# A change to a kernel

A Trainium2 kernel in raw Bass. Each change is traced through the code before it is run; then its result is given, and at the end why.

## The inputs

From the reference program:

~~~python
D_MODEL = 2048
BATCH = 1
SEQ = 512
DEPTH = 1
CHUNK = 64
D_MIX = D_MODEL
ATTN_WIDTH = D_MIX // 2
SSD_WIDTH = D_MIX - ATTN_WIDTH
ATTN_HEAD_DIM = 128
ATTN_Q_HEADS = ATTN_WIDTH // ATTN_HEAD_DIM
ATTN_KV_HEADS = 2
ROPE_THETA = 500000.0
ROPE_PARTIAL_DIV = 4
IDX_HEADS = 16
IDX_HEAD_DIM = 64
IDX_TOPK_MAX = 256
Q_BLOCK = 128
SSD_HEAD_DIM = 64
SSD_HEADS = SSD_WIDTH // SSD_HEAD_DIM
SSD_GROUPS = 4
SSD_HEADS_PER_GROUP = SSD_HEADS // SSD_GROUPS
SSD_STATE = 128
SSD_CONV = 4
SSD_CHUNK = CHUNK
SSD_XBC_WIDTH = SSD_WIDTH + 2 * SSD_GROUPS * SSD_STATE
DEEPNORM_ALPHA = (2.0 * DEPTH) ** 0.25
DEEPNORM_BETA = (8.0 * DEPTH) ** -0.25
LN_EPS = 1e-5
RMS_EPS = 1e-5
IN_WIDTHS = (
    ATTN_Q_HEADS * ATTN_HEAD_DIM,
    ATTN_KV_HEADS * ATTN_HEAD_DIM,
    ATTN_KV_HEADS * ATTN_HEAD_DIM,
    ATTN_WIDTH,
    IDX_HEADS * IDX_HEAD_DIM,
    IDX_HEAD_DIM,
    IDX_HEADS,
    SSD_WIDTH,
    SSD_XBC_WIDTH,
    SSD_HEADS,
)
IN_TOTAL = sum(IN_WIDTHS)
VALUE_COL = 2
def setup_inputs(seed=0):
    out = dict(first_inputs(seed))
    for name, value in second_inputs(seed + 1).items():
        if name != "x":
            out[name + "_2"] = value
    return out
def setup_inputs(seed=0):
    import zlib
    import numpy as np
    out = dict(_drawn_inputs(seed))
    spreads = {}
    factors = {'conv_b': 7.585,
     'ln_b': 3.834,
     'norm1_g_2': 5.291,
     'gm_norm_g_2': 8.0,
     'gm_bs_2': 4.269,
     'q_norm_g_2': 8.0,
     'k_norm_g_2': 8.0,
     'out_norm_g_2': 6.091,
     'norm2_g_2': 4.954,
     'b_group_2': 8.0,
     'b_route_2': 8.0}
    for name, (base, spread) in spreads.items():
        noise = np.random.default_rng([zlib.crc32(name.encode()), seed]).standard_normal(out[name].shape)
        drawn = base * np.exp(spread * noise) if base else spread * noise
        out[name] = __import__('jax').numpy.asarray(drawn.astype(out[name].dtype))
    for name, factor in factors.items():
        out[name] = (out[name] * factor).astype(out[name].dtype)
    return out
~~~

## The kernel

This version passes the check below. Parts that the changes do not touch are left out, as marked.

~~~python
import concourse.bass as bass
from concourse import mybir
from contextlib import ExitStack
import numpy as np
F32 = mybir.dt.float32
I32 = mybir.dt.int32
ALU = mybir.AluOpType
ACT = mybir.ActivationFunctionType
AX = mybir.AxisListType
P = 128
S = 512
D = 2048
TT = S // P
KD = D // P
BLK = 64
NE, NG, EPG, DE = 32, 4, 8, 256
NBLK = 48
QH, KVH, DH = 8, 2, 128
IH, ID = 16, 64
TOPK = 128
SG, SR, SP_ = 4, 4, 64
ALPHA = 2.0 ** 0.25
NEG = -1e30
OUT_OF_REACH = -3.3e38
TAKEN = -3.4e38
C_Q, C_K, C_ZA, C_QI, C_KI, C_Z, C_XBC, C_DT = 0, 1024, 1536, 2560, 3584, 3664, 4688, 6736
# ... lines 27 to 30 left out
    def rope(rot, theta=500000.0):
        half = rot // 2
        inv = np.float32(theta) ** (-np.arange(half, dtype=np.float32) * np.float32(2.0) / np.float32(rot))
        ang = (tok[:, :, None] * inv.astype(np.float32)[None, None, :]).astype(np.float32)
        c, s = np.cos(ang.astype(np.float64)), np.sin(ang.astype(np.float64))
        return (np.concatenate([c, c], -1).reshape(P, -1), np.concatenate([s, -s], -1).reshape(P, -1))
# ... lines 37 to 62 left out
CONST, COLS = host_constants()
class Steps:
    def __init__(self, eng, own):
        self.eng, self.own, self.n, self.last, self.counts = eng, own, 0, None, {}
    def do(self, ins, sem=None, value=None):
        if sem is None:
            self.n += 1
            ins.then_inc(self.own, 1)
            self.last = (self.own, self.n)
        else:
            if value is None:
                value = self.counts[sem.name] = self.counts.get(sem.name, 0) + 1
            ins.then_inc(sem, 1)
            self.last = (sem, value)
    def settle(self):
        self.eng.wait_ge(*self.last)
def program(nc, a, out):
    ctx = ExitStack()
    with ctx:
        def sb(name, shape, dt=F32):
            return ctx.enter_context(nc.sbuf_tensor(name, shape, dt))
        sems = {}
        def sem(name):
            if name not in sems:
                sems[name] = ctx.enter_context(nc.semaphore(name))
            return sems[name]
        RX = sb("RX", [P, 8192])
        RH = sb("RH", [P, 8192])
        RM = sb("RM", [P, 8192])
        RW = sb("RW", [P, 8192])
        RA = sb("RA", [P, 10240])
        RG = sb("RG", [P, 6144])
        cst = sb("cst", [P, CONST.shape[1]])
        C = {k: cst[:, i:j] for k, (i, j) in COLS.items()}
        ident = C["ident"]
        ps = [ctx.enter_context(nc.psum_tensor(f"bank{i}", [P, 512], F32)) for i in range(8)]
        X = RX[:, :].rearrange("p (k t) -> p k t", k=KD)
        H = RH[:, :].rearrange("p (t d) -> p t d", t=TT)
        Hx = RH[:, :].rearrange("p (t q k) -> p t k q", t=TT, k=KD)
        M = RM[:, :].rearrange("p (k t) -> p k t", k=KD)
        W = RW[:, :].rearrange("p (s k n) -> p s k n", s=4, k=4)
# ... lines 104 to 110 left out
        SL = RA[:, 2048:4096].rearrange("p (s t) -> p s t", s=4)
        CV = RA[:, 4096:5120].rearrange("p (s t) -> p s t", s=2)
        RAW = RA[:, 5120:7168].rearrange("p (s t) -> p s t", s=4)
# ... lines 114 to 121 left out
        Z = RM[:, 0:4096].rearrange("p (t e) -> p t e", t=TT)
# ... lines 123 to 126 left out
        V = RA[:, 1536:2560].rearrange("p (t e) -> p t e", t=TT)
        BIAS = [RA[:, 3072:3200], RA[:, 3200:3456], RA[:, 9216:9600], RA[:, 2560:3072]]
        R = [RA[:, b:b + 512] for b in (3584, 4096, 7680, 8192)]
        Pb = [x.rearrange("p (h n) -> p h n", h=4) for x in (RA[:, 4608:6656], RX[:, 2048:4096])]
        T = RA[:, 4608:6656].rearrange("p (t n) -> p t n", t=TT)
        PT = [x.rearrange("p (k n) -> p k n", k=4) for x in (RA[:, 6656:8704], RX[:, 4096:6144])]
        RT = RA[:, 6656:7680].rearrange("p (s n) -> p s n", s=2)
        TK = RA[:, 8704:9216].rearrange("p (t n) -> p t n", t=TT)
# ... lines 135 to 137 left out
        XN = RM[:, :].rearrange("p (t d) -> p t d", t=TT)
        XNx = RM[:, :].rearrange("p (t q k) -> p t k q", t=TT, k=KD)
        XNh = RM[:, :].rearrange("p (t h q j) -> p t h j q", t=TT, h=2, j=8)
        VA = RA[:, 0:2048].rearrange("p (t e) -> p t e", t=TT)
        UA = RA[:, 2048:4096].rearrange("p (t e) -> p t e", t=TT)
        T2 = RA[:, 4096:6144].rearrange("p (t e) -> p t e", t=TT)
        V2 = RA[:, 6144:8192].rearrange("p (t e) -> p t e", t=TT)
        SQ = RA[:, 8192:10240].rearrange("p (t e) -> p t e", t=TT)
        qT2 = RM[:, 0:2048].rearrange("p (h t) -> p h t", h=4)
        kT2 = RM[:, 2048:4096].rearrange("p (h t) -> p h t", h=4)
        Y = RM[:, 4096:8192].rearrange("p (t e) -> p t e", t=TT)
        yT = RX[:, 0:4096].rearrange("p (k t) -> p k t", k=8)
        off = [0, 512, 896, 1152]
        TRI = 1280
        SPall, ATall, EAall = ([RX[:, b + TRI * w:b + TRI * (w + 1)] for w in range(2)] for b in (0, 2 * TRI, 4 * TRI))
        def tri(part, j):
            return part[:, off[j]:off[j] + S - P * j]
        YSQ = RX[:, 4096:8192].rearrange("p (t e) -> p t e", t=TT)
# ... lines 156 to 170 left out
        SM = sb("SM", [P, TT, 96])
# ... lines 172 to 198 left out
        MV = sb("MV", [P, 6, KD])
# ... lines 200 to 208 left out
        WS = RG[:, 2560:3072].rearrange("p (g t) -> p g t", g=4)
        WR = RG[:, 3072:3648].rearrange("p (k e) -> p k e", k=KD)
        br = sb("br", [P, 36])
        L = RA[:, 6144:6288].rearrange("p (t e) -> p t e", t=TT)
# ... lines 213 to 227 left out
        EM = RA[:, 6768:6896].rearrange("p (t e) -> p t e", t=TT)
# ... lines 229 to 238 left out
        IDX = [sb(f"IDX{u}", [P, 1], I32) for u in range(2)]
        gates_d = nc.dram_tensor("gates_d", (2, D), F32, kind="Internal").ap()
        xn2_d = nc.dram_tensor("xn2_d", (S, D), F32, kind="Internal").ap()
        slot_d = nc.dram_tensor("slot_d", ((NBLK + 2) * BLK, 2), I32, kind="Internal").ap()
        ys_d = nc.dram_tensor("ys_d", (NBLK * BLK, D), F32, kind="Internal").ap()
# ... lines 244 to 266 left out
        def plan(key, b):
            use[key] = (b, times[b])
            times[b] += 1
        aux = [0]
        def plan_aux(key):
            plan(key, 4 + aux[0] % 4)
            aux[0] += 1
        def posts(c):
            kind = chunks[c][0]
            i = c - first[kind]
            if kind == "xbc":
                return [("T", c, j) for j in range(4)] if i < 3 else []
            if kind == "small":
                return [("T", c, 0)]
            if kind in ("q", "qi", "q2", "k2"):
                return [("T", c, j) for j in range(4)]
            if kind == "kv":
                return [("T", c, j) for j in range(2)]
            return []
        MODSUM = {3 * (v + 1): v for v in range(6)}
        STAGES = [list(range(0, 7)), list(range(7, 14)), list(range(14, 18)), list(range(18, 23)), list(range(23, 27))]
        CUM_AT = first["small"] + 1
        IX_AT = first["q"]
        IX = [(hd, i) for hd in range(IH) for i in range(1, TT)]
        GROUPS = [(i, g) for i in range(TT) for g in range(KVH)]
# ... lines 292 to 312 left out
                    plan(("G", i), i % 2)
                    plan(("AC", i), 2 + i % 2)
                    plan(("Y", i), 4 + i % 2)
                    if i < 12:
                        plan(("ST", i), 6 + i % 2)
                for ct in range(8):
                    plan_aux(("ZT", ct))
            if n == 1:
                for i in range(TT):
                    for g in range(KVH):
                        for r in range(4):
                            plan(("S", i, 4 * g + r), r)
                        for kb in range(i + 1):
                            plan(("PT", i, g, kb), 4 + kb % 3)
                        plan(("PV", i, g), 7)
            if n == 2:
                for kt in range(KD):
                    plan_aux(("hT", kt))
                plan_aux("wsT")
            if n == 3:
                for tt in range(TT):
                    plan_aux(("SPG", tt))
                for h in range(4):
                    for j in range(4):
                        plan(("Z", h, j), 4 * (h % 2) + j)
                    plan(("O", h), 4 * (h % 2) + 3)
                for ct in range(8):
                    plan_aux(("yT", ct))
            if n == 4:
                for kt in range(KD):
                    plan_aux(("h2T", kt))
                plan_aux("router")
                plan_aux("rank")
        bank_full = [sem(f"bank_full{i}") for i in range(8)]
        bank_free = [sem(f"bank_free{i}") for i in range(8)]
        def filled(eng, key):
            b, n = use[key]
            eng.wait_ge(bank_full[b], n + 1)
            return ps[b]
        def freed(key):
            b, n = use[key]
            return bank_free[b], n + 1
        phase = {k: sem("phase_" + k) for k in ("pe", "act", "dve", "pool", "sp")}
        phases = {k: 0 for k in phase}
        def barrier(eng, me, who=("pe", "act", "dve")):
            eng.sem_inc(phase[me], 1)
            phases[me] += 1
            for o in who:
                if o != me:
                    eng.wait_ge(phase[o], phases[me])
        small_landed = sem("small_landed")
        x_landed = sem("x_landed")
        slot_free = sem("slot_free")
        w_landed = [sem(f"w_landed{i}") for i in range(4)]
        mod_landed = [sem("mod_landed0"), sem("mod_landed1")]
        mod_used = sem("mod_used")
        mod_ready = sem("mod_ready")
        xT_dve, xT_act = sem("xT_dve"), sem("xT_act")
        SMALL = []
        N_SMALL = 23
        PH_MOE = 10
        block = ctx.enter_context(nc.Block())
        def bcast_row(row):
            return row.partition_broadcast(P)
        @block.sync
        def _(sp):
            ws = a["conv_w"][0].rearrange("t (j p) -> (t j) p", p=P)
            SMALL.append((cst[:, :], a["const"]))
            SMALL.append((ccol[:, :], a["c_2"].rearrange("b (p k) -> (b p) k", k=KD)))
            SMALL.append((packrow[0:64, :], ws))
            SMALL.append((packrow[64:80, :], a["conv_b"].rearrange("l (j p) -> (l j) p", p=P)))
            SMALL.append((packrow[80:88, :], a["ssd_norm_w"].rearrange("l (j p) -> (l j) p", p=P)))
            SMALL.append((packrow[88:96, :], a["out_norm_g_2"].rearrange("l (j p) -> (l j) p", p=P)))
            SMALL.append((packrow[96:97, :], a["q_norm_g_2"]))
            SMALL.append((packrow[97:98, :], a["k_norm_g_2"]))
            SMALL.append((packrow[98:102, :], a["gm_bs_2"][0]))
            SMALL.append((dtb[:, :], bcast_row(a["dt_bias"][0])))
            SMALL.append((alog[:, :], bcast_row(a["a_log"][0])))
            SMALL.append((dsk[:, :], bcast_row(a["d_skip"][0])))
            by_k = lambda x, v: x[v * D:(v + 3) * D].rearrange("(v p k) -> p v k", v=3, k=KD)
            by_half = lambda x, v: x[v * D:(v + 1) * D].rearrange("(h q j) -> q h j", h=2, j=8)
            for dst, src in ((bmod, a["b_mod_2"]), (lmod, a["mod_layer_2"][0])):
                SMALL.append((dst[:, 0:3, :], by_k(src, 0)))
                for vec in (3, 4):
                    SMALL.append((dst[:, vec, :].rearrange("q (h j) -> q h j", h=2), by_half(src, vec)))
            SMALL.append((bmod[:, 5, :], a["b_mod_2"][5 * D:6 * D].rearrange("(p k) -> p k", k=KD)))
            SMALL.append((lmod[:, 5, :], a["mod_layer_2"][0, 5 * D:6 * D].rearrange("(p k) -> p k", k=KD)))
            SMALL.append((n1g[:, :], a["norm1_g_2"][0].rearrange("(p k) -> p k", k=KD)))
            SMALL.append((n2g[:, :].rearrange("q (h j) -> q h j", h=2), by_half(a["norm2_g_2"][0], 0)))
            SMALL.append((br[:, 0:4], bcast_row(a["b_group_2"][0])))
            SMALL.append((br[:, 4:36], bcast_row(a["b_route_2"][0])))
            ident_cols = slice(*COLS["ident"])
            sp.dma_start(ident, a["const"][:, ident_cols]).then_inc(sem("ident_landed"), 16)
            n = 0
            for c, q in loads:
                kind, w, col, width, kk, _ = chunks[c]
                if n >= 4:
                    sp.wait_ge(slot_free, n - 3)
                if kk == 16 and w.tensor.name != a["w_out"].tensor.name:
                    rows = w.rearrange("(p k) n -> p k n", k=KD)
                else:
                    rows = w.rearrange("(k p) n -> p k n", p=P)
                if kind == "small":
                    sp.dma_start(W[:, n % 4, :, 0:80], rows[:, 4 * q:4 * q + 4, C_KI:C_KI + 80]).then_inc(w_landed[n % 4], 16)
                    sp.dma_start(W[:, n % 4, :, 80:96], rows[:, 4 * q:4 * q + 4, C_DT:C_DT + 16]).then_inc(w_landed[n % 4], 16)
                else:
                    sp.dma_start(W[:, n % 4, :, :], rows[:, 4 * q:4 * q + 4, col:col + 512]).then_inc(w_landed[n % 4], 16)
                n += 1
                if n == 1:
                    sp.wait_ge(x_landed, 16 * TT)
                    rest = slice(ident_cols.stop, None)
                    sp.dma_start(cst[:, rest], a["const"][:, rest]).then_inc(sem("const_landed"), 16)
                if n == 4:
                    for dst, src in SMALL[1:]:
                        sp.dma_start(dst, src).then_inc(small_landed, 16)
            sp.wait_ge(sem("routed"), 1)
            for me in ("pe", "act", "dve"):
                sp.wait_ge(phase[me], PH_MOE)
            blocks = sp.value_load(nbi[0:1, 0:1], min_val=1, max_val=NBLK)
            wgv = a["w_gate_2"][0].rearrange("e (h p j) n -> e p h j n", h=2, j=8)
            wuv = a["w_up_2"][0].rearrange("e (h p j) n -> e p h j n", h=2, j=8)
            wdv = a["w_down_2"][0].rearrange("e (m p) n -> e p m n", p=P)
            with sp.Fori(0, NBLK // 2) as i:
                with sp.If(i * 2 < blocks):
                    for u in range(2):
                        e = sp.value_load(blki[0:1, bass.ds(i * 2 + u, 1)], min_val=0, max_val=NE - 1)
                        sp.wait_ge(sem(f"up_done{u}"), i + 1)
                        sp.dma_start(WGt[u], wgv[e]).then_inc(sem(f"wg_landed{u}"), 16)
                        sp.dma_start(WUt[u], wuv[e]).then_inc(sem(f"wu_landed{u}"), 16)
                        sp.wait_ge(sem(f"down_done{u}"), i + 1)
                        sp.dma_start(WDt[u], wdv[e]).then_inc(sem(f"wd_landed{u}"), 16)
        @block.gpsimd
        def _(pool):
            st = Steps(pool, sem("pool_done"))
            st.do(nc.gpsimd.memset(zidx[:, :], 0))
            st.settle()
            pool.dma_start(slot_d.rearrange("(p n) o -> p (n o)", p=P), zidx[:, :]).then_inc(sem("idx_cleared"), 16)
            wm = a["w_mod_2"].rearrange("(p k) n -> p k n", k=KD)
            for s in range(6 * KD):
                v, kt = divmod(s, KD)
                if s == 40:
                    for me in ("pe", "act", "dve"):
                        pool.wait_ge(phase[me], 1)
                    pool.wait_ge(small_landed, 16 * N_SMALL)
                    pool.wait_ge(sem("dtA_ready"), 1)
                    pool.wait_ge(sem("cum_exp"), 1)
                    for c in range(TT):
                        def heads(x):
                            return x.rearrange("p (h e) -> p h e", e=64)
                        def per_head(x):
                            return x.unsqueeze(2).to_broadcast([P, 16, 64])
                        if c >= 2:
                            filled(pool, ("Y", 4 * (c - 1) - 1))
                            filled(pool, ("ST", 4 * (c - 1) - 1))
                        st.do(nc.gpsimd.tensor_tensor(heads(xdt[:, c % 2, :]), heads(xs[:, c, :]), per_head(dt_[:, c, :]), ALU.mult))
                        st.settle()
                        st.do(nc.gpsimd.tensor_tensor(heads(xdd[:, c % 2, :]), heads(xdt[:, c % 2, :]), per_head(dec[:, c, :]), ALU.mult),
                              sem("xd_ready"))
                        st.do(nc.gpsimd.tensor_tensor(heads(xs[:, c, :]), heads(xs[:, c, :]), per_head(dsk[:, :]), ALU.mult), sem("skip_ready"))
                if s == 0:
                    pool.wait_ge(x_landed, 16 * TT)
                if s >= 2:
                    pool.wait_ge(mod_used, s - 1)
                if s == 75:
                    for me in ("pe", "act", "dve"):
                        pool.wait_ge(phase[me], 3)
                    st.do(nc.gpsimd.memset(RX[:, 0:D], 0.0))
                    st.settle()
                    spare = ys_d[16 * BLK:, :].rearrange("(n p) d -> p n d", p=P)
                    pool.dma_start(spare, RX[:, 0:D].unsqueeze(1).to_broadcast([P, (NBLK - 16) * BLK // P, D])).then_inc(sem("ys_cleared"), 16)
                pool.dma_start(mring[:, s % 2, :], wm[:, kt, v * D:(v + 1) * D]).then_inc(mod_landed[s % 2], 16)
            pool.wait_ge(sem("routed"), 1)
            pool.wait_ge(sem("idx_cleared"), 16)
            for k in range(2):
                for tt in range(TT):
                    pool.indirect_dma_start(out=slot_d, out_offset=bass.IndirectOffsetOnAxis(ap=sli[:, k, tt:tt + 1], axis=0),
                                            in_=toki[:, tt, :], in_offset=None).then_inc(sem("idx_stored"), 16)
            pool.wait_ge(sem("idx_stored"), 128)
            pool.wait_ge(sem("xn_stored"), 16)
            for me in ("pe", "act", "dve"):
                pool.wait_ge(phase[me], PH_MOE)
            blocks = pool.value_load(nbi[0:1, 0:1], min_val=1, max_val=NBLK)
            slot_rows = slot_d.rearrange("(b s) o -> b s o", s=BLK)
            xn2_rows = xn2_d.rearrange("t (h d) -> (t h) d", h=2)
            def gather(block, w, before):
                pool.wait_ge(sem(f"t_done{w}"), before + 1)
                for half in range(2):
                    pool.dma_start(IDX[w][64 * half:64 * half + 64, :], slot_rows[block][:, half:half + 1], allow_slow_non_contiguous=True).then_inc(sem(f"id_landed{w}"), 16)
                pool.wait_ge(sem(f"id_landed{w}"), before * 32 + 32)
                pool.sem_inc(sem("pool_passed"), 1)
                pool.indirect_dma_start(out=xg[w], out_offset=None, in_=xn2_rows,
                                        in_offset=bass.IndirectOffsetOnAxis(ap=IDX[w][:, 0:1], axis=0)).then_inc(sem(f"xg_landed{w}"), 16)
            gather(0, 0, 0)
            with pool.Fori(0, NBLK // 2) as i:
                with pool.If(i * 2 < blocks):
                    gather(i * 2 + 1, 1, i)
                    gather(i * 2 + 2, 0, i + 1)
            for me in ("act", "dve", "pe"):
                pool.wait_ge(phase[me], PH_MOE + 1)
            for tt in range(TT):
                if tt >= 2:
                    pool.wait_ge(sem("picked_used"), tt - 1)
                for k in range(2):
                    pool.indirect_dma_start(out=picked[tt % 2][k], out_offset=None, in_=ys_d,
                                            in_offset=bass.IndirectOffsetOnAxis(ap=sli[:, k, tt:tt + 1], axis=0)).then_inc(sem(f"picked_landed{tt % 2}"), 16)
        @block.tensor
        def _(pe):
            def claim(key):
                b, n = use[key]
                if n:
                    pe.wait_ge(bank_free[b], n)
                return ps[b]
            def full(ins, key):
                ins.then_inc(bank_full[use[key][0]], 1)
                last[0] = (bank_full[use[key][0]], use[key][1] + 1)
            last = [None]
            def bar():
                pe.wait_ge(*last[0])
                barrier(pe, "pe")
            def transposes(key, srcs):
                bk = claim(key)
                for n, src in enumerate(srcs):
                    ins = nc.tensor.transpose(bk[0:src.shape[1], n * P:n * P + src.shape[0]], src, ident[0:src.shape[0], 0:src.shape[0]])
                full(ins, key)
            def project(c):
                kind, w, col, width, kk, token_major = chunks[c]
                act = {"out": M, "out2": yT}.get(kind, X)
                banks = []
                for kt in range(kk):
                    s, count = load_of[c, kt // 4]
                    if kt % 4 == 0:
                        pe.wait_ge(w_landed[s], count)
                    if c == 0:
                        pe.wait_ge(*freed(("xT", kt)))
                    for j in range(4):
                        key = ("P", c, j)
                        if kt == 0:
                            banks.append(claim(key))
                        if token_major:
                            ins = nc.tensor.matmul(banks[j][:, 0:width], act[:, kt, j * P:(j + 1) * P], W[:, s, kt % 4, 0:width],
                                                   start=kt == 0, stop=kt == kk - 1)
                        else:
                            ins = nc.tensor.matmul(banks[j][:, :], W[:, s, kt % 4, j * P:(j + 1) * P], act[:, kt, :],
                                                   start=kt == 0, stop=kt == kk - 1)
                        if kt == kk - 1:
                            full(ins, key)
                            if j == 3:
                                pe.wait_ge(*last[0])
                                pe.sem_inc(slot_free, 1)
                        elif kt % 4 == 3 and j == 3:
                            ins.then_inc(slot_free, 1)
                    if c == 0 and kt + 4 < kk:
                        turn_x(kt + 4)
            def mod_sum(v):
                bk = claim(("mod", v))
                pe.wait_ge(mod_ready, v + 1)
                for n in range(4):
                    rhs = macc_halves[:, :, 256 * n:256 * n + 256] if v in (3, 4) else macc[:, 512 * n:512 * n + 512]
                    ins = nc.tensor.matmul(bk[32 * n:32 * n + 32, :], C["ones"][:, 0:32], rhs, start=True, stop=True)
                full(ins, ("mod", v))
            def post(c):
                kind = chunks[c][0]
                i = c - first[kind]
                for key in posts(c):
                    j = key[2]
                    if kind == "xbc":
                        pe.wait_ge(sem("silu_done"), 4 * i + j + 1)
                        src = SL[:, j, :] if i < 2 else bfm[:, j, :]
                        transposes(key, [src[:, tt * P:(tt + 1) * P] for tt in range(TT)])
                    elif kind == "small":
                        pe.wait_ge(sem("ki_ready"), 1)
                        transposes(key, [TK[:, tt, :] for tt in range(TT)])
                    elif kind in ("q2", "k2"):
                        pe.wait_ge(sem("norm_ready"), 2 if kind == "k2" else 1)
                        transposes(key, [T2[:, tt, j * P:(j + 1) * P] for tt in range(TT)])
                    else:
                        pe.wait_ge(sem("rope_ready"), c - first["qi"] + 1)
                        transposes(key, [T[:, tt, j * P:(j + 1) * P] for tt in range(TT)])
            def index_scores():
                pe.wait_ge(sem("index_turned"), 1)
                for hd, i in IX:
                    bk = claim(("IX", i, hd))
                    lo, nk = 64 * (hd % 2), (i + 1) * P
                    full(nc.tensor.matmul(bk[:, 0:nk], qiT[lo:lo + 64, hd // 2, i * P:nk], kiT[lo:lo + 64, 0:nk], start=True, stop=True),
                         ("IX", i, hd))
            def step_sums():
                bk = claim("cum")
                pe.wait_ge(sem("dtA_ready"), 1)
                flat = dtA[:, :, :].rearrange("p t h -> p (t h)")
                nc.tensor.matmul(bk[:, 0:64], C["upto"], flat, start=True, stop=True)
                full(nc.tensor.matmul(bk[:, 64:128], C["ones"], flat, start=True, stop=True), "cum")
# ... lines 604 to 618 left out
            def turn_x(kt):
                transposes(("xT", kt), [Hx[:, tt, kt, :] for tt in range(TT)])
# ... lines 621 to 626 left out
            def ssd_front(i):
                c, g = divmod(i, SG)
                bk = claim(("G", i))
                full(nc.tensor.matmul(bk[:, 0:P], bfm[:, g, c * P:(c + 1) * P], cfm[:, g, c * P:(c + 1) * P], start=True, stop=True), ("G", i))
                bk = claim(("AC", i))
                nc.tensor.matmul(bk[:, :], C["before"], neg_ident.unsqueeze(1).to_broadcast([P, SR, P]), start=True, stop=True)
                for r in range(SR):
                    ins = nc.tensor.matmul(bk[:, r * P:(r + 1) * P], dtA[:, c, 4 * g + r:4 * g + r + 1].to_broadcast([P, P]), C["upto"],
                                           start=False, stop=True, skip_group_check=True)
                full(ins, ("AC", i))
# ... lines 637 to 662 left out
            def logits(k):
                i, g = GROUPS[k]
                for r in range(4):
                    key = ("S", i, 4 * g + r)
                    bk = claim(key)
                    nk = (i + 1) * P
                    full(nc.tensor.matmul(bk[:, 0:nk], qT[:, 4 * g + r, i * P:nk], kT[:, g, 0:nk], start=True, stop=True), key)
# ... lines 670 to 700 left out
            def scores(h):
                for j in range(4):
                    bk = claim(("Z", h, j))
                    n = S - P * j
                    full(nc.tensor.matmul(bk[:, 0:n], kT2[:, h, j * P:(j + 1) * P], qT2[:, h, j * P:S], start=True, stop=True), ("Z", h, j))
            def log_a(h):
                pe.wait_ge(sem("fail_ready"), h + 1)
                for j in range(4):
                    bk = ps[use["Z", h, j][0]]
                    n = S - P * j
                    for jj in range(j, 4):
                        nc.tensor.matmul(bk[:, (jj - j) * P:n], C["neg_from"] if jj == j else C["neg_ones"], tri(SPall[h % 2], jj),
                                         start=False, stop=False, skip_group_check=True)
                    ins = nc.tensor.matmul(bk[:, 0:P], ident, C["not_before"], start=False, stop=True, skip_group_check=True)
                    ins.then_inc(sem("log_a_ready"), 1)
            def values(h):
                pe.wait_ge(sem("a_ready"), h + 1)
                bk = claim(("O", h))
                for i in range(TT):
                    for j in range(i + 1):
                        ins = nc.tensor.matmul(bk[:, i * P:(i + 1) * P], tri(ATall[h % 2], j)[:, (i - j) * P:(i - j + 1) * P], V2[:, j, h * P:(h + 1) * P],
                                               start=j == 0, stop=j == i)
                full(ins, ("O", h))
# ... lines 724 to 755 left out
                    nc.tensor.matmul(bk[:, tt * NE:(tt + 1) * NE], C["before"] if s == tt else C["ones"], EM[:, s, :], start=s == 0, stop=s == tt)
# ... lines 757 to 765 left out
            def turn(block, w, before):
                pe.wait_ge(sem(f"xg_landed{w}"), before * 16 + 16)
                if block is not None:
                    pe.wait_ge(sem("t_taken"), block + 1)
                pe.sem_inc(sem("pe_passed"), 1)
                for j in range(8):
                    ins = nc.tensor.transpose(ps[j // 4][:, (j % 4) * P:(j % 4 + 1) * P], xgx[w][:, j, :], ident)
                ins.then_inc(sem(f"t_done{w}"), 1)
# ... lines 774 to 806 left out
            def fn(dst, src, func, s=None, v=None, **kw):
                st.do(nc.scalar.activation(dst, src, func, **kw), s, v)
            def bar():
                st.settle()
                barrier(act, "act")
# ... lines 812 to 916 left out
            def decays(i):
                c, g = divmod(i, SG)
                bk = filled(act, ("AC", i))
                if i >= 2:
                    act.wait_ge(sem("decay_ready"), i - 1)
                for r in range(SR):
                    h = 4 * g + r
                    fn(Dm[:, i % 2, r, :], bk[:, r * P:(r + 1) * P], ACT.Exp, *(freed(("AC", i)) if r == SR - 1 else (None, None)),
                       bias=nacum[:, c, h:h + 1])
                st.settle()
                act.sem_inc(sem("diff_exp"), 1)
            def squares(i):
                c, g = divmod(i, SG)
                act.wait_ge(sem("gate_done"), i + 1)
                fn(sqj, Z[:, c, g * 256:(g + 1) * 256], ACT.Square, accum_out=ss[:, i:i + 1])
                st.settle()
                act.sem_inc(sem("ms_summed"), 1)
# ... lines 934 to 946 left out
            def exps(k):
                i, g = GROUPS[k]
                nk = (i + 1) * P
                act.wait_ge(sem("max_ready"), k + 1)
                for r in range(4):
                    p = Pb[k % 2][:, r, 0:nk]
                    fn(p, p, ACT.Exp, bias=nm[:, k % 2, r:r + 1], accum_out=sm[:, k % 2, r:r + 1])
                st.settle()
                act.sem_inc(sem("exp_done"), 1)
# ... lines 956 to 981 left out
            def norm_hidden(n):
                act.wait_ge(sem("msq_ready"), n + 1)
                fn(rs[:, 0:4], rs[:, 0:4], ACT.Sqrt, sem("msq_root"))
                st.settle()
                for tt in range(TT // 2, TT):
                    fn(XN[:, tt, :], H[:, tt, :], ACT.Copy, sem("xn_ready_act"), scale=rs[:, tt:tt + 1])
# ... lines 988 to 1002 left out
            def soften(h):
                act.wait_ge(sem("abs_ready"), h + 1)
                fn(EAall[h % 2], EAall[h % 2], ACT.Exp)
                st.settle()
# ... lines 1007 to 1038 left out
            st.settle()
            act.sem_inc(sem("h2T_act"), 8)
            act.dma_start(xn2_d.rearrange("(t p) d -> p t d", p=P), XN).then_inc(sem("xn_stored"), 16)
            act.wait_ge(sem("group_in"), 1)
            fn(r4[:, :, :], r4[:, :, :], ACT.Exp, sem("group_exp"))
            act.wait_ge(sem("pair_in"), 1)
            fn(e2v[:, :], e2v[:, :], ACT.Exp, sem("pair_exp"))
            act.wait_ge(sem("xn_stored"), 16)
            bar()
            act.wait_ge(sem("routed"), 1)
            blocks = act.value_load(nbi[0:1, 0:1], min_val=1, max_val=NBLK)
            ysb = ys_d.rearrange("(b s) d -> b s d", s=BLK)
            for u in range(2):
                act.sem_inc(sem(f"y_stored{u}"), 32)
            with act.Fori(0, NBLK // 2) as i:
                with act.If(i * 2 < blocks):
                    for u in range(2):
                        act.wait_ge(sem(f"up_done{u}"), i + 2)
                        nc.scalar.activation(GUs[u], ps[2][:, 0:256], ACT.Copy).then_inc(sem("gu_copied"), 1)
                        act.wait_ge(sem("gu_turned"), i * 2 + u + 1)
                        nc.scalar.activation(SGt[u], ps[3][:, 0:256].rearrange("p (m x s) -> p m x s", m=2, x=2)[:, :, 0, :], ACT.Silu).then_inc(sem("silu_gate"), 1)
                        act.wait_ge(sem("y_taken_dve"), i * 2 + u + 2)
                        for half in range(2):
                            act.dma_start(ysb[i * 2 + u][:, 1024 * half:1024 * half + 1024], yb[u][64 * half:64 * half + 64, :]).then_inc(sem(f"y_stored{u}"), 16)
            pairs = (blocks + 1) // 2
            act.wait_ge(sem("y_stored0"), pairs * 32 + 32)
            act.wait_ge(sem("y_stored1"), pairs * 32 + 32)
            act.sem_inc(phase["act"], 1)
            for me in ("dve", "pe"):
                act.wait_ge(phase[me], PH_MOE + 1)
            for tt in range(TT):
                act.wait_ge(sem("out_ready"), tt + 1)
                act.dma_start(out[0, tt * P:(tt + 1) * P, :], H[:, tt, :]).then_inc(sem("out_stored"), 16)
            act.wait_ge(sem("out_stored"), 16 * TT)
        @block.vector
        def _(dve):
            v = nc.vector
            st = Steps(dve, sem("dve_done"))
            def bar():
                st.settle()
                barrier(dve, "dve")
            def tt_(dst, x, y, op, s=None, n=None):
                st.do(v.tensor_tensor(dst, x, y, op), s, n)
            def ts(dst, x, s1, s2, op0, op1=None, s=None, n=None):
                if op1 is None:
                    st.do(v.tensor_scalar(dst, x, s1, None, op0), s, n)
                else:
                    st.do(v.tensor_scalar(dst, x, s1, s2, op0, op1), s, n)
            def stt(dst, x, sc, y, op0, op1, s=None, n=None):
                st.do(v.scalar_tensor_tensor(out=dst, in0=x, scalar=sc, in1=y, op0=op0, op1=op1), s, n)
            def per(x, shape):
                return x.unsqueeze(len(x.shape)).to_broadcast(shape)
            mod_step = [0]
            def mod_steps(n):
                for _ in range(n):
                    s = mod_step[0]
                    vec, kt = divmod(s, KD)
                    dve.wait_ge(mod_landed[s % 2], 16 * (s // 2 + 1))
                    if kt == 0:
                        if s:
                            filled(dve, ("mod", vec - 1))
                        ts(macc, mring[:, s % 2, :], csil[:, kt:kt + 1], None, ALU.mult, s=mod_used)
                    else:
                        st.settle()
                        stt(macc, mring[:, s % 2, :], csil[:, kt:kt + 1], macc, ALU.mult, ALU.add, s=mod_used)
                    mod_step[0] += 1
                    if kt == KD - 1:
                        st.settle()
                        dve.sem_inc(mod_ready, 1)
            def mod_take(vec):
                key = ("mod", vec)
                bk = filled(dve, key)
                if vec in (3, 4):
                    shape = "p (h b j) -> p h b j"
                    own = per(C["own32"].unsqueeze(1).to_broadcast([P, 2, 32]), [P, 2, 32, 8])
                    modm = macc[:, 0:S].rearrange(shape, h=2, j=8)
                    tt_(modm, bk[:, :].rearrange(shape, h=2, j=8), own, ALU.mult, *freed(key))
                    st.settle()
                    st.do(v.tensor_reduce(MV[:, vec, :].rearrange("p (h j) -> p h j", h=2), modm.rearrange("p h b j -> p h j b"), AX.X, ALU.add))
                else:
                    modm = macc[:, 0:S].rearrange("p (b k) -> p b k", k=KD)
                    tt_(modm, bk[:, :].rearrange("p (b k) -> p b k", k=KD), per(C["own32"], [P, 32, KD]), ALU.mult, *freed(key))
                    st.settle()
                    st.do(v.tensor_reduce(MV[:, vec, :], modm.rearrange("p b k -> p k b"), AX.X, ALU.add))
                st.settle()
                tt_(MV[:, vec, :], MV[:, vec, :], bmod[:, vec, :], ALU.add)
                st.settle()
                tt_(MV[:, vec, :], MV[:, vec, :], lmod[:, vec, :], ALU.add, sem("mod_out"))
                st.settle()
            def time_steps():
                ts(neg_ident, ident, NEG, None, ALU.mult)
                tt_(dtx[:, :, :], SM[:, :, 80:96], dtb[:, :].unsqueeze(1).to_broadcast([P, TT, 16]), ALU.add)
                st.settle()
                ts(dmx[:, :, :], dtx[:, :, :], 0.0, None, ALU.max)
                stt(dna[:, :, :], dtx[:, :, :], -1.0, dtx[:, :, :], ALU.mult, ALU.min, s=sem("dt_in"))
                dve.wait_ge(sem("dt_log"), 1)
                tt_(dt_[:, :, :], dna[:, :, :], dmx[:, :, :], ALU.add)
                st.settle()
                stt(dtA[:, :, :], dt_[:, :, :], -1.0, ea[:, :].unsqueeze(1).to_broadcast([P, TT, 16]), ALU.mult, ALU.mult, s=sem("dtA_ready"))
            def take_sums():
                bk = filled(dve, "cum")
                ts(nacum[:, :, :].rearrange("p t h -> p (t h)"), bk[:, 0:64], -1.0, None, ALU.mult)
                st.do(v.tensor_copy(tot[:, :, :].rearrange("p t h -> p (t h)"), bk[:, 64:128]), *freed("cum"))
                st.settle()
                tt_(dec[:, :, :], tot[:, :, :], nacum[:, :, :], ALU.add, s=sem("cum_ready"))
            def index_sums():
                for m, (hd, i) in enumerate(IX):
                    nk = (i + 1) * P
                    sem_, n = freed(("IX", i, hd))
                    filled(dve, ("IX", i, hd))
                    dve.wait_ge(sem_, n)
                    w = wi[:, i, hd:hd + 1]
                    r = R[m % len(R)][:, 0:nk]
                    if hd == 0:
                        ts(BIAS[i], r, w, None, ALU.mult, s=sem("relu_used"))
                    else:
                        dve.wait_ge(sem("relu_used"), m + 1 - (TT - 1))
                        stt(BIAS[i], r, w, BIAS[i], ALU.mult, ALU.add, s=sem("relu_used"))
            def choose():
                ts(BIAS[0], C["late_chunk"], NEG, None, ALU.mult)
                done = [0] * TT
                def step(i, ins):
                    st.do(ins)
                    done[i] = st.n
                dve.wait_ge(sem("relu_used"), len(IX))
                for i in range(1, TT):
                    diag = BIAS[i][:, i * P:(i + 1) * P]
                    step(i, v.scalar_tensor_tensor(out=diag, in0=C["late_chunk"], scalar=OUT_OF_REACH, in1=diag, op0=ALU.mult, op1=ALU.add))
                for _ in range(TOPK // 8):
                    for i in range(1, TT):
                        dve.wait_ge(st.own, done[i])
                        step(i, v.max(m8[:, i, :], BIAS[i]))
                    for i in range(1, TT):
                        dve.wait_ge(st.own, done[i])
                        step(i, v.match_replace(out=BIAS[i], in_to_replace=m8[:, i, :], in_values=BIAS[i], imm_value=TAKEN))
                for i in range(1, TT):
                    dve.wait_ge(st.own, done[i])
                    step(i, v.tensor_scalar(BIAS[i], BIAS[i], -3.35e38, NEG, ALU.is_gt, ALU.mult))
            def mod_hook(c):
                if c < 18:
                    mod_steps((6, 5, 5)[c % 3])
            for kt in range(0, KD, 2):
                st.do(v.tensor_copy(X[:, kt, :], filled(dve, ("xT", kt))[:, :]), *freed(("xT", kt)))
            dve.wait_ge(sem("const_landed"), 16)
            dve.wait_ge(small_landed, 16 * N_SMALL)
            st.do(v.tensor_copy(pack[:, 0:102], filled(dve, "pack")[:, 0:102]), *freed("pack"))
            st.settle()
            ts(pack[:, 102:103], pack[:, 96:97], float(DH) ** -0.5, None, ALU.mult)
            dve.wait_ge(sem("csil_ready"), 1)
            def rotate(view, cos, sin, heads, half):
                for tt in range(TT):
                    x = view[:, tt]
                    n = heads * 2 * half
                    A = RT[:, 0, 0:n].rearrange("p (h d) -> p h d", h=heads)
                    B = RT[:, 1, 0:n].rearrange("p (h d) -> p h d", h=heads)
                    co = C[cos][:, tt * 2 * half:(tt + 1) * 2 * half].unsqueeze(1).to_broadcast([P, heads, 2 * half])
                    si = C[sin][:, tt * 2 * half:(tt + 1) * 2 * half].unsqueeze(1).to_broadcast([P, heads, 2 * half])
                    tt_(A, x, co, ALU.mult)
                    tt_(B, x, si, ALU.mult)
                    st.settle()
                    tt_(x[:, :, 0:half], A[:, :, 0:half], B[:, :, half:2 * half], ALU.add)
                    tt_(x[:, :, half:2 * half], A[:, :, half:2 * half], B[:, :, 0:half], ALU.add)
                    st.settle()
            def inv_mean(dst, src, n, eps, s):
                ts(dst, src, 1.0 / n, eps, ALU.mult, ALU.add)
                st.settle()
                st.do(v.reciprocal(dst, dst), s)
            def work(c):
                kind = chunks[c][0]
                i = c - first[kind]
                if kind == "xbc":
                    for j in range(4):
                        key = ("P", c, j)
                        dve.wait_ge(*freed(key))
                        bk = RAW[:, j, :]
                        e = 4 * i + j
                        if e >= 2:
                            dve.wait_ge(sem("silu_done"), e - 1)
                        y = CV[:, j % 2, :]
                        ts(y, bk[:, :], pack[:, 48 + e:49 + e], pack[:, 64 + e:65 + e], ALU.mult, ALU.add)
                        for k in (1, 2, 3):
                            st.settle()
                            stt(y[:, k:S], bk[:, 0:S - k], pack[:, 16 * (3 - k) + e:16 * (3 - k) + e + 1], y[:, k:S], ALU.mult, ALU.add)
                        st.settle()
                        dve.sem_inc(sem("conv_done"), 1)
                elif kind == "small":
                    dve.wait_ge(sem("copied"), 1)
                    for half in range(2):
                        st.do(v.tensor_copy(TK[:, :, 64 * half:64 * half + 64], SM[:, :, 0:64]))
                    ts(wi[:, :, :], SM[:, :, 64:80], 1.0 / 32, None, ALU.mult)
                    st.settle()
                    rotate(TK[:, :, :].rearrange("p t (h d) -> p t h d", h=2)[:, :, :, 0:16], "cos_i", "sin_i", 2, 8)
                    dve.sem_inc(sem("ki_ready"), 1)
                elif kind in ("q", "kv", "qi"):
                    dve.wait_ge(sem("copied"), c - first["qi"] + 2)
                    if kind == "q":
                        rotate(T[:, :, :].rearrange("p t (h d) -> p t h d", h=4)[:, :, :, 0:32], "cos_a", "sin_a", 4, 16)
                    elif kind == "kv":
                        rotate(T[:, :, 0:256].rearrange("p t (h d) -> p t h d", h=2)[:, :, :, 0:32], "cos_a", "sin_a", 2, 16)
                    else:
                        rotate(T[:, :, :].rearrange("p t (h d) -> p t h d", h=8)[:, :, :, 0:16], "cos_i", "sin_i", 8, 8)
                    dve.sem_inc(sem("rope_ready"), 1)
                elif kind == "out":
                    if i == 0:
                        dve.wait_ge(x_landed, 32 * TT)
                    for tt in range(TT):
                        key = ("P", c, tt)
                        part = H[:, tt, i * 512:(i + 1) * 512]
                        stt(part, part, ALPHA, filled(dve, key)[:, :], ALU.mult, ALU.add, *freed(key))
                        st.settle()
                        st.do(v.bn_stats(bst[:, tt, i, :], part))
                elif kind in ("va", "q2", "k2"):
                    n = ("va", "q2", "k2").index(kind)
                    dve.wait_ge(sem("copied"), 7 + n)
                    if kind == "va":
                        tt_(SQ, VA, VA, ALU.mult)
                        st.settle()
                    sq = SQ[:, :, :].rearrange("p t (h d) -> p (t h) d", d=P)
                    st.do(v.tensor_reduce(ss[:, 0:16], sq, AX.X, ALU.add))
                    st.settle()
                    inv_mean(rs[:, 0:16], ss[:, 0:16], P, 1e-6, sem("mean_ready"))
                    dve.wait_ge(sem("root_ready"), n + 1)
                    buf = VA if kind == "va" else T2
                    x = buf[:, :, :].rearrange("p t (h d) -> p (t h) d", d=P)
                    tt_(x, x, per(rs[:, 0:16], [P, 16, P]), ALU.mult)
                    st.settle()
                    if kind == "va":
                        tt_(VA, VA, gmg[:, :].unsqueeze(1).to_broadcast([P, TT, 512]), ALU.mult)
                    else:
                        dve.sem_inc(sem("norm_ready"), 1)
                elif kind == "out2":
                    if i == 0:
                        dve.wait_ge(sem("gate_landed"), 48)
                    for tt in range(TT):
                        key = ("P", c, tt)
                        tt_(gtmp, filled(dve, key)[:, :], gate[:, i * 512:(i + 1) * 512], ALU.mult, *freed(key))
                        st.settle()
                        part = H[:, tt, i * 512:(i + 1) * 512]
                        tt_(part, part, gtmp, ALU.add, sem("part_ready"))
                        st.settle()
            def stage(n):
                for c in STAGES[n]:
                    if c in MODSUM:
                        mod_take(MODSUM[c])
                    if c == IX_AT:
                        index_sums()
                    if c == CUM_AT:
                        take_sums()
                    work(c)
                    if chunks[c][0] == "small":
                        time_steps()
                    if c == IX_AT:
                        choose()
                    mod_hook(c)
            stage(0)
            bar()
            dve.wait_ge(sem("cum_exp"), 1)
            def heads(x, n=64):
                return x.rearrange("p (h e) -> p h e", e=n)
            def middle(i):
                dve.wait_ge(sem("diff_exp"), i + 1)
                bk = filled(dve, ("G", i))
                st.do(v.tensor_tensor(Mt[:, i % 2], Dm[:, i % 2], bk[:, 0:P].unsqueeze(1).to_broadcast([P, SR, P]), ALU.mult), *freed(("G", i)))
                st.settle()
                dve.sem_inc(sem("decay_ready"), 1)
            def back(i):
                c, g = divmod(i, SG)
                cols = slice(g * 256, (g + 1) * 256)
                st.settle()
                bk = filled(dve, ("Y", i))
                dve.wait_ge(sem("skip_ready"), c + 1)
                skip = xs[:, c, cols]
                if c:
                    tt_(heads(t1), heads(bk[:, 256:512]), per(eac[:, c, 4 * g:4 * g + 4], [P, 4, 64]), ALU.mult)
                    tt_(skip, bk[:, 0:256], skip, ALU.add)
                    st.settle()
                    st.do(v.tensor_tensor(t1, skip, t1, ALU.add), *freed(("Y", i)))
                else:
                    tt_(t1, bk[:, 0:256], skip, ALU.add, *freed(("Y", i)))
                st.settle()
                z = Z[:, c, cols]
# ... lines 1320 to 1359 left out
            def normalise(k):
                nk = (GROUPS[k][0] + 1) * P
                dve.wait_ge(sem("exp_done"), k + 1)
                st.do(v.reciprocal(rc[:, k % 2, :], sm[:, k % 2, :]))
                st.settle()
                p = Pb[k % 2][:, :, 0:nk]
                tt_(p, p, per(rc[:, k % 2, :], [P, 4, nk]), ALU.mult, sem("probs_ready"))
            def take(k):
                i, g = GROUPS[k]
                key = ("PV", i, g)
                bk = filled(dve, key)
                o = M[:, 4 * g:4 * g + 4, i * P:(i + 1) * P]
                tt_(o, o, bk[:, :].rearrange("p (r q) -> p r q", r=4), ALU.mult, *freed(key))
# ... lines 1373 to 1400 left out
            def norm_hidden(n):
                inv_mean(rs[:, 0:4], ss[:, 0:4], D, 1e-6, sem("msq_ready"))
                dve.wait_ge(sem("msq_root"), n + 1)
                for tt in range(TT // 2):
                    ts(XN[:, tt, :], H[:, tt, :], rs[:, tt:tt + 1], None, ALU.mult, s=sem("xn_ready"))
# ... lines 1406 to 1423 left out
            def negative_abs(h):
                if h >= 2:
                    dve.wait_ge(sem("log_a_ready"), 4 * (h - 1))
                for j in range(4):
                    z = filled(dve, ("Z", h, j))[:, 0:S - P * j]
                    ts(tri(SPall[h % 2], j), z, 0.0, None, ALU.max)
                st.settle()
                for j in range(4):
                    z = ps[use["Z", h, j][0]][:, 0:S - P * j]
                    stt(tri(EAall[h % 2], j), tri(SPall[h % 2], j), -2.0, z, ALU.mult, ALU.add)
                st.settle()
                dve.sem_inc(sem("abs_ready"), 1)
            def softplus(h):
                dve.wait_ge(sem("log_ready"), h + 1)
                tt_(SPall[h % 2], SPall[h % 2], EAall[h % 2], ALU.add)
                st.settle()
                for j in range(4):
                    part = tri(SPall[h % 2], j)[:, 0:P]
                    tt_(part, part, C["before"], ALU.mult)
                st.settle()
                dve.sem_inc(sem("fail_ready"), 1)
            def take_values(h):
                key = ("O", h)
                bk = filled(dve, key)
                st.do(v.tensor_copy(Y[:, :, 512 + h * P:512 + (h + 1) * P], bk[:, :].rearrange("p (t d) -> p t d", t=TT)), *freed(key))
# ... lines 1449 to 1490 left out
            def first_of(onehot, scratch_max, width):
                rank = C["rank4" if width == 4 else "rank8"].unsqueeze(1).to_broadcast([P, TT, width])
                st.settle()
                tt_(onehot, onehot, rank, ALU.mult)
                st.settle()
                st.do(v.tensor_reduce(scratch_max, onehot, AX.X, ALU.max))
                st.settle()
                tt_(onehot, onehot, per(scratch_max, [P, TT, width]), ALU.is_equal)
                st.settle()
# ... lines 1500 to 1571 left out
            def take_turned(block, w, before):
                dve.wait_ge(sem(f"t_done{w}"), before + 2)
                dve.wait_ge(sem(f"up_done{w}"), before + 1)
                for n in range(2):
                    part = slice(4 * n, 4 * n + 4)
                    ins = v.tensor_tensor(xmul[:, part], ps[n][:, :].rearrange("p (j h s) -> p j h s", j=4, h=2),
                                          per(by_chunk(G2[:, :])[:, part], [P, 4, 2, BLK]), ALU.mult)
                ins.then_inc(sem("t_taken"), 1)
                dve.wait_ge(sem("t_taken"), block + 2)
                v.tensor_tensor(xgT[w], xmul, per(by_chunk(MV[:, 3, :]), [P, 8, 2, BLK]), ALU.add).then_inc(sem("xt_ready"), 1)
            def by_chunk(x):
                return x.rearrange("p (h j) -> p j h", h=2)
# ... lines 1584 to 1607 left out
_INS = ["x", "w_in", "w_out", "conv_w", "conv_b", "dt_bias", "a_log", "d_skip", "ssd_norm_w", "ln_g", "ln_b", "c_2",
# ... lines 1609 to 1611 left out
def kernel(**inputs):
# ... lines 1613 to 1616 left out
    for name in _INS:
        arr = np.ascontiguousarray(inputs[name])
        arrays[f"in_{name}"] = arr
        args[name] = nc.dram_tensor(f"in_{name}", arr.shape, mybir.dt.from_np(arr.dtype), kind="ExternalInput").ap()
    arrays["in_const"] = CONST
    args["const"] = nc.dram_tensor("in_const", CONST.shape, F32, kind="ExternalInput").ap()
    out = nc.dram_tensor("out_0", (1, S, D), F32, kind="ExternalOutput").ap()
# ... lines 1624 to 1627 left out
~~~

## The check

Each version is built for the chip and then run in the instruction-level simulator with its race detector on. The run must end, and the outputs must be finite and agree with the reference within bounds. A version can fail by a data race, a semaphore race, a deadlock, NaN or inf, wrong values, a read of memory that it has not written, or a refusal by the build. The simulator fills memory that was never written with NaN and refuses most reads of bytes that still belong to an earlier tile.

## Change 1, to the kernel above

~~~diff
--- before.py
+++ after.py
@@ -450,7 +450,7 @@
             wm = a["w_mod_2"].rearrange("(p k) n -> p k n", k=KD)
             for s in range(6 * KD):
                 v, kt = divmod(s, KD)
-                if s == 40:
+                if s == 34:
                     for me in ("pe", "act", "dve"):
                         pool.wait_ge(phase[me], 1)
                     pool.wait_ge(small_landed, 16 * N_SMALL)
@@ -1176,7 +1176,7 @@
                     step(i, v.tensor_scalar(BIAS[i], BIAS[i], -3.35e38, NEG, ALU.is_gt, ALU.mult))
             def mod_hook(c):
                 if c < 18:
-                    mod_steps((6, 5, 5)[c % 3])
+                    mod_steps({6: 0, 7: 8, 8: 8}.get(c, (6, 5, 5)[c % 3]))
             for kt in range(0, KD, 2):
                 st.do(v.tensor_copy(X[:, kt, :], filled(dve, ("xT", kt))[:, :]), *freed(("xT", kt)))
             dve.wait_ge(sem("const_landed"), 16)
~~~

### Trace

1. Hunk one moves the Pool SSD block (writes `xdt`, `xdd`, `xs`; increments `xd_ready`, `skip_ready`; waits on phases, `small_landed`, `dtA_ready`, `cum_exp`, Y/ST banks) from before load 40 to before load 34 of `mring`. Hunk two changes the DVE `mod_steps` counts for c = 6, 7, 8 from 6, 5, 5 to 0, 8, 8. It touches `macc`, `mring`, `mod_landed`, `mod_used`, and when steps 32 to 42 run.

2. Step totals. Old cumulative counts after c = 0..8 are 6, 11, 16, 22, 27, 32, 38, 43, 48. New ones are 6, 11, 16, 22, 27, 32, 32, 40, 48. From c = 9 the default applies, giving 64 after c = 11, 80 after 14 and 96 after 17. The total 96 equals `6 * KD`, so every load is consumed.

3. Can Pool reach its block? The test `if s == 34` stands before that trip's `pool.wait_ge(mod_used, s - 1)`. The last wait ahead of it belongs to s = 33 and needs `mod_used >= 32`. DVE performs steps 0..31 by the end of c = 5, in stage 0, giving exactly 32. A first trip: s = 2 waits for 1. A middle trip: s = 17 waits for 16. Both come from steps whose loads are already issued. The block is reached.

4. Can DVE reach phase 1 while Pool stands there? Stage 0 is c = 0..6 and consumes steps 0..31. Pool has issued 0..33, so `dve.wait_ge(mod_landed[s % 2], 16 * (s // 2 + 1))` at s = 31 needs 256 on `mod_landed[1]`, which load 31 supplies. The new trip c = 6 asks for no step. With only hunk one, steps 34..37 in c = 6 would have waited for loads behind the block, and the block waits for the DVE phase: a cycle. Hunk two removes those steps from c = 6. Old margin: 38 used, 40 issued; new margin: 32 used, 34 issued.

5. After the barrier, c = 7 needs steps 32..39. Loads 32 and 33 are issued before the block; 34 waits for `mod_used >= 33`, from step 32 in c = 7, and 39 waits for 38, from step 37. Does the block itself wait for c = 7? It waits for phase 1, `small_landed`, `dtA_ready` and `cum_exp`, and, for c = 2 and 3, `filled` on Y/ST of i = 3 and 7. The DVE waits `cum_exp` immediately after its stage-0 barrier, and the printed `back` needs `skip_ready`, which the block supplies. None of these is a mod step. Part of the SSD loop is left out, but the 96 steps are all accounted for by the hooks, so it can hold none.

6. `mring` reuse: load s overwrites the slot of step s − 2 and waits `mod_used >= s - 1`, which counts steps 0..s − 2. Load 34 writes slot 0 only after step 32. Each slot has one load in flight per `mod_landed` semaphore, so the Trainium skill's DMA warning about two transfers sharing a semaphore is met: step 32 waits for 272 on semaphore 0, the seventeenth load there.

7. `macc` at step 32. Is it overwritten while vector 1 is unfinished? PE reads it in `mod_sum(1)` after `mod_ready` 2, incremented after step 31 in c = 5. At c = 6, `mod_take(1)` waits `filled`, uses `macc[:, 0:S]` as scratch and settles after the reduce. Step 32 in c = 7 again calls `filled(dve, ("mod", vec - 1))` before writing. The reader is finished. `macc` is now dead through the SSD phase instead of holding a partial sum, which cannot expose any new overlap.

8. Barrier coverage: `bar` calls `st.settle()`. At c = 6 there is no mod step to be `last`, so what is? `mod_take(1)` ends with `sem("mod_out")` and a settle, and any instruction of `work(6)` updates `last` through `st.do`. The DVE queue is strict FIFO, and the last named increment is waited on either way. The chunk table is left out; `work` settles its branches before handing on.

9. The later schedule. `mod_ready` 3 fires at step 47, in c = 8 before and after, and `mod_take(2)` is at c = 9. PE therefore meets `mod_sum` in the same places. `s == 75` waits phase 3; DVE needs steps 70..74 in c = 13, whose loads precede it. This part is unchanged.

10. The new step 33 in c = 7 is read-modify-write of `macc`; `st.settle()` waits for `mod_used` 33 ahead of it, as the Trainium skill demands for same-engine read-after-write on VectorE. Accumulation order within each vector stays 0..15, so values are identical.

11. The riskiest new point is the Pool stop at 34 against the stage-0 barrier. It is closed by the count 32 after c = 5 with `6: 0`, and by the `mod_used` wait standing behind the block. No fault was found; a clean run is the forecast.

Verdict before the run: it passes the check (chance of passing: 95 in 100).

### Result

The version passed the check. It also gave the right result on a Trainium2 chip.

## Why change 1 passed

A near version deadlocked:

~~~text
DeadlockException: Deadlock detected!
simulate(): machine quiescent with 40 timeline(s) still parked — deadlock:
  Core 0: PE waits for PL, PL waits for DVE, DVE waits for PE.
  The program has branches, so an instruction said to be still to come may never run.
  Core 0: PE is stuck at I-1448 (Matmult, kernel.py:644): xd_ready (Sem151) is 0 and must be >= 1. PL I-444 (TensorTensor, kernel.py:469) would add 1, but comes 11 instr
~~~

From that version to this one:

~~~diff
--- before.py
+++ after.py
@@ -451,5 +451,5 @@
             for s in range(6 * KD):
                 v, kt = divmod(s, KD)
-                if s == 40:
+                if s == 34:
                     for me in ("pe", "act", "dve"):
                         pool.wait_ge(phase[me], 1)
~~~

The easiest break is the Pool block's position relative to the DVE steps. Load s of `mring` passes `pool.wait_ge(mod_used, s - 1)`, and `{6: 0, 7: 8, 8: 8}` leaves 32 steps done when stage 0 ends. Load 33 needs 32 and issues. With `if s == 34` the block stands ahead of load 34's wait for 33, so Pool goes straight to `xdt` and `xdd` and increments `xd_ready`. DVE asks for no load beyond 31 before its barrier, so phase 1 is reached too.

The near version kept `if s == 40` with the same late step counts. Pool then had to issue loads 34 to 39 first, and load 34 waits for `mod_used` 33. Step 32, which supplies it, is in c = 7, after the SSD phase. PE sits at a matmul with `xd_ready` at 0, the Pool multiply that would add 1 lies ahead, and DVE waits for PE in the SSD work, likely for a Y bank. That is the cycle PE, PL, DVE in the message, which does not name the pair for Pool, likely `mod_used`.

The rule comes from the code: no load issued before the block may need a step that runs after the SSD phase.

The trace in hindsight. The forecast was right. Step 3 decided it, with steps 4 and 5: `mod_used >= 32` is enough before the block, and no earlier step needs a load behind it. The near version's deadlock confirms that boundary from the other side.

Step 8 is false in "`work` settles its branches before handing on": the printed `out` branch ends in `st.do(v.bn_stats(bst[:, tt, i, :], part))` and the `va` branch in a `tt_`, neither followed by a settle. The settle in `bar` covers the stage end, so the conclusion stands.

Steps 5 and 8 touch left-out lines: the rest of the SSD loop and the chunk table. The pass settles both for the simulator. The hunk-one-only cycle in step 4 was not run.

To carry over. When a block inside a prefetch loop moves, or its consumer's steps are rescheduled, compare the consumer count reached before the block's phase with the count demanded by the last load ahead of the block. Check as well that the consumer needs no load behind the block before that phase.
